# A change to a kernel

A Trainium2 kernel in raw Bass. Each change is traced through the code before it is run; then its result is given, and at the end why.

## The inputs

From the reference program:

~~~python
D_MODEL = 2048
BATCH = 1
SEQ = 256
DEPTH = 2
N_EVEN = (DEPTH + 1) // 2
N_ODD = DEPTH // 2
RMS_EPS = 1e-6
HG_HEADS = 8
HG_KDIM = 128
HG_VDIM = D_MODEL // 2 // HG_HEADS
HG_CHUNK = 64
HG_K_TOTAL = HG_HEADS * HG_KDIM
HG_V_TOTAL = HG_HEADS * HG_VDIM
SB_HEADS = 8
SB_HEAD_DIM = D_MODEL // 2 // SB_HEADS
SB_BLOCK = 128
SB_TOTAL = SB_HEADS * SB_HEAD_DIM
AB_SIZES = (HG_K_TOTAL, HG_K_TOTAL, HG_V_TOTAL, HG_V_TOTAL, SB_TOTAL, SB_TOTAL, SB_TOTAL)
AB_IN_DIM = sum(AB_SIZES)
AB_SPLITS = tuple(int(v) for v in np.cumsum(AB_SIZES)[:-1])
MIX_WIDTH = HG_V_TOTAL + SB_TOTAL
POOL_WINDOWS = (2, 4, 8, 16)
N_POOL_GROUPS = len(POOL_WINDOWS)
POOL_GROUP = D_MODEL // N_POOL_GROUPS
FFN_HIDDEN = -(-8 * D_MODEL // (3 * 256)) * 256
kernel_name = 'hgrn2_stickbreak_pool_hybrid'
_drawn_inputs = setup_inputs
def setup_inputs(seed: int = 0) -> dict:
    key = jax.random.key(seed)
    ks = jax.random.split(key, 14)
    f32 = jnp.float32
    nrm = lambda k, shape, fan_in: jax.random.normal(k, shape, f32) * (fan_in ** -0.5)
    return {
        'x': jax.random.normal(ks[0], (BATCH, SEQ, D_MODEL), f32),
        'mix_norm': 1.0 + 0.02 * jax.random.normal(ks[1], (DEPTH, D_MODEL), f32),
        'ffn_norm': 1.0 + 0.02 * jax.random.normal(ks[2], (DEPTH, D_MODEL), f32),
        'final_norm': 1.0 + 0.02 * jax.random.normal(ks[3], (D_MODEL,), f32),
        'ab_w_in': nrm(ks[4], (N_EVEN, D_MODEL, AB_IN_DIM), D_MODEL),
        'lb_logits': 0.1 * jax.random.normal(ks[5], (N_EVEN + 1, HG_K_TOTAL), f32),
        'hg_out_norm': 1.0 + 0.02 * jax.random.normal(ks[6], (N_EVEN, HG_VDIM), f32),
        'ab_w_out': nrm(ks[7], (N_EVEN, MIX_WIDTH, D_MODEL), MIX_WIDTH),
        'pool_w': nrm(ks[8], (N_ODD, N_POOL_GROUPS, POOL_GROUP, POOL_GROUP), POOL_GROUP),
        'pool_scale': 1.0 + 0.02 * jax.random.normal(ks[9], (N_ODD, D_MODEL), f32),
        'ffn_w_gate': nrm(ks[10], (DEPTH, D_MODEL, FFN_HIDDEN), D_MODEL),
        'ffn_w_up': nrm(ks[11], (DEPTH, D_MODEL, FFN_HIDDEN), D_MODEL),
        'ffn_w_down': nrm(ks[12], (DEPTH, FFN_HIDDEN, D_MODEL), FFN_HIDDEN),
    }
def setup_inputs(seed=0):
    import zlib
    import numpy as np
    out = dict(_drawn_inputs(seed))
    spreads = {}
    factors = {'mix_norm': 2.741,
     'ffn_norm': 3.272,
     'final_norm': 2.939,
     'lb_logits': 8.0,
     'hg_out_norm': 6.301,
     'pool_scale': 4.78}
    for name, (base, spread) in spreads.items():
        noise = np.random.default_rng([zlib.crc32(name.encode()), seed]).standard_normal(out[name].shape)
        drawn = base * np.exp(spread * noise) if base else spread * noise
        out[name] = __import__('jax').numpy.asarray(drawn.astype(out[name].dtype))
    for name, factor in factors.items():
        out[name] = (out[name] * factor).astype(out[name].dtype)
    return out
~~~

## The kernel

This version passes the check below. Parts that the changes do not touch are left out, as marked.

~~~python
from contextlib import ExitStack, contextmanager
import concourse.bass as bass
from concourse import mybir
F32 = mybir.dt.float32
F32R = mybir.dt.float32r
U32 = mybir.dt.uint32
ALU = mybir.AluOpType
ACT = mybir.ActivationFunctionType
AX = mybir.AxisListType
P = 128
TOKENS = 256
D = 2048
DT = D // P
FFN = 5632
HEADS = 8
PAIRS = HEADS // 2
EPS = 1e-6
RING = 4
COLS = 256
DEPTH = 8
SLOT = DEPTH * COLS
QA, FA, IA, GA, QB, KB, VB = (1024 * n for n in range(7))
UNITS = (4, 4, 3)
WIDE = 512
WINDOWS = (2, 4, 8, 16)
GROUPS = len(WINDOWS)
SPILL = 16
HG_LINKS = 30
LEVELS = 7
S_V, J_V = (0, 12), (0, 5)
S_QK, J_QK = (4, 8, 16, 20), (1, 3, 6, 8)
HG_SLOTS, HG_JOBS = 8, 4
S_HG, J_HG = 24, 10
X_HG = 2 * PAIRS
S_OUTB, J_OUTB = S_HG + HG_SLOTS * PAIRS, J_HG + HG_JOBS * PAIRS
S_OUTA, J_OUTA = S_OUTB + 8, J_OUTB + 4
UNIT_ALL = sum(UNITS)
FFN_SLOTS = 8 * UNIT_ALL + 4 * UNIT_ALL
FFN_JOBS = 2 * UNIT_ALL + 4 * len(UNITS)
S_FFN0, J_FFN0 = S_OUTA + 8, J_OUTA + 4
S_POOL, J_POOL = S_FFN0 + FFN_SLOTS, J_FFN0 + FFN_JOBS
S_FFN1, J_FFN1 = S_POOL + GROUPS, J_POOL + GROUPS
SLOTS, JOBS = S_FFN1 + FFN_SLOTS, J_FFN1 + FFN_JOBS
T_OUT, T_H0 = 0, 4
T_POOL = T_H0 + UNIT_ALL
T_MIX = T_POOL + 4
T_H1 = T_MIX + 4
T_HIDDEN = (T_H0, T_H1)
N_MIX0, N_FFN0, N_MIX1, N_FFN1, N_FINAL = range(5)
V_MIX, V_FFN, V_LB, V_HGN, V_ALL = 0, 32, 64, 80, 81
def ffn_groups(s0, j0):
    out, u = [], 0
    for n in UNITS:
        out.append((s0, j0, u, n))
        s0, j0, u = s0 + 12 * n, j0 + 2 * n + 4, u + n
    return out
class Count:
    def __init__(self, base, stride=0, i=0):
        self.base, self.stride, self.i = base, stride, i
    def __add__(self, k):
        return Count(self.base + k, self.stride, self.i)
    def times(self, k):
        return Count(self.base * k, self.stride * k, self.i)
    def lap(self):
        return Count(self.base // RING, self.stride // RING, self.i)
    @property
    def place(self):
        assert self.stride % RING == 0
        return self.base % RING
    @property
    def parity(self):
        assert self.stride % 2 == 0
        return self.base % 2
    @property
    def value(self):
        return self.base + self.i * self.stride if self.stride else self.base
def need(eng, semaphore, count):
    v = count.value if isinstance(count, Count) else count
    if not (isinstance(v, int) and v <= 0):
        eng.wait_ge(semaphore, v)
class Chain:
    def __init__(self, eng, sem):
        self.eng, self.sem, self.base, self.n, self.used = eng, sem, 0, 0, 0
    def link(self, ins):
        ins.then_inc(self.sem, 1)
        self.n += 1
    def settle(self):
        self.eng.wait_ge(self.sem, self.base + self.n)
    @contextmanager
    def loop(self, first, end, per):
        start = self.base + self.n
        with self.eng.Fori(first, end) as i:
            self.base, self.n = i * per + (start - first * per), 0
            yield i
            assert self.n == per, f"{self.n} links in a loop's body"
        self.base, self.n = start + (end - first) * per, 0
def one(tile):
    v = tile.value if isinstance(tile, Count) else tile
    return slice(v, v + 1) if isinstance(v, int) else bass.ds(v, 1)
def both(tile):
    v = tile.value
    return slice(v, v + 2) if isinstance(v, int) else bass.ds(v, 2)
def tiles_of(p):
    return both(p.times(2))
def trunk(nc, x, mix_norm, ffn_norm, final_norm, ab_w_in, lb_logits, hg_out_norm, ab_w_out,
          pool_w, pool_scale, w_gate, w_up, w_down, out):
    with ExitStack() as ctx:
        def sb(name, shape, dt=F32):
            return ctx.enter_context(nc.sbuf_tensor(name, shape, dt))
        def sem(name):
            return ctx.enter_context(nc.semaphore(name))
        def semaphores(name, n):
            return [sem(f"{name}{i}") for i in range(n)]
# ... lines 114 to 119 left out
        ident = sb("ident", [P, P])
        ones = sb("ones", [P, P])
        vecs = sb("vecs", [P, V_ALL])
        vrows = sb("vrows", [P, P])
# ... lines 124 to 135 left out
        def pair(a):
            return work[:, a:a + 512].rearrange("p (c t) -> p c t", c=2)
# ... lines 138 to 160 left out
        main = ctx.enter_context(nc.psum_tensor("main", [P, 4, 512], F32))
        aux = ctx.enter_context(nc.psum_tensor("aux", [P, 4, 512], F32))
        def start_bank(n):
            return (main if n < 4 else aux)[:, n % 4, :].rearrange("p (c t) -> p c t", c=2)
        def bank(job):
            return main[:, 2 * job.parity:2 * job.parity + 2, :]
# ... lines 167 to 174 left out
        vec_T = sem("vec_T")
        vecs_ready = sem("vecs_ready")
        lb_diff = sem("lb_diff")
        lb_ready = sem("lb_ready")
        h_hi = sem("h_hi")
# ... lines 180 to 191 left out
        row_rstd = sem("row_rstd")
# ... lines 193 to 196 left out
        h_ready = sem("h_ready")
# ... lines 198 to 210 left out
        w_T = sem("w_T")
        sb_pv = sem("sb_pv")
        z_done = sem("z_done")
        level_done = sem("level_done")
        diag_done = sem("diag_done")
        hg_pv = sem("hg_pv")
        hg_mean = sem("hg_mean")
        out_stored = sem("out_stored")
        dve_chain = sem("dve_chain")
        vec_loaded = sem("vec_loaded")
        pool_chain = sem("pool_chain")
        turned = sem("turned")
        turn_hi = sem("turn_hi")
        turn_taken = sem("turn_taken")
        sq_done = sem("sq_done")
        row_sum = sem("row_sum")
        gate_sig = sem("gate_sig")
        hid_made = sem("hid_made")
        x_mixed = sem("x_mixed")
# ... lines 230 to 237 left out
        def _(sp):
            x_rows = x[0].rearrange("(h p) d -> p h d", p=P)
            def load_x(c):
                sp.dma_start(xn[:, :, WIDE * c:WIDE * (c + 1)], x_rows[:, :, WIDE * c:WIDE * (c + 1)]
                             ).then_inc(x_loaded[c], 16)
            def load(s, src, depth):
                need(sp, lo_ready, s + (1 - RING))
                size = depth * src.shape[-1]
                dst = raw[:, s.place, 0:size].rearrange("p (k c) -> p k c", k=depth)
                sp.dma_start(dst, src).then_inc(raw_loaded[s.place], 16)
            def block_rows(w, row, depth, col):
                return w[row:row + depth * P, bass.ds(col, COLS)].rearrange("(k p) c -> p k c", p=P)
            def wide_rows(w, row, col, depth=4):
                return w[row:row + depth * P, col:col + WIDE].rearrange("(k p) c -> p k c", p=P)
            def first_half(a):
                return raw[:, 0, 1024 * a:1024 * (a + 1)].rearrange("p (k c) -> p k c", k=2)
            load_x(0)
            sp.dma_start(first_half(0), wide_rows(ab_w_in[0], 0, VB, 2)).then_inc(raw_first, 16)
            load_x(1)
            sp.dma_start(first_half(1), wide_rows(ab_w_in[0], 2 * P, VB, 2)).then_inc(raw_loaded[0], 16)
            load(Count(1), wide_rows(ab_w_in[0], WIDE, VB), 4)
            for k in (2, 3):
                load_x(k)
                load(Count(k), wide_rows(ab_w_in[0], WIDE * k, VB), 4)
            for v in range(2):
                if v == 1:
                    for k in range(4):
                        load(Count(S_V[v] + k), wide_rows(ab_w_in[0], WIDE * k, VB + WIDE * v), 4)
                for p in (2 * v, 2 * v + 1):
                    for n, part in enumerate((QB, KB)):
                        for half in range(2):
                            load(Count(S_QK[p] + 2 * n + half),
                                 block_rows(ab_w_in[0], 1024 * half, DEPTH, part + COLS * p), DEPTH)
            with sp.Fori(1, PAIRS + 1) as p:
                for n, part in enumerate((FA, QA, IA, GA)):
                    for half in range(2):
                        load(Count(S_HG + 2 * n + half - HG_SLOTS, HG_SLOTS, p),
                             block_rows(ab_w_in[0], 1024 * half, DEPTH, p * COLS + (part - COLS)), DEPTH)
            for s0, row in ((S_OUTB, 1024), (S_OUTA, 0)):
                for m in range(4):
                    for i in range(2):
                        load(Count(s0 + 2 * m + i), wide_rows(ab_w_out[0], row + WIDE * i, WIDE * m), 4)
            sp.wait_ge(hg_out, PAIRS)
            sp.dma_start(across, pool_scale[0].partition_broadcast(P)).then_inc(scale_loaded, 16)
            for layer, s_ffn in enumerate((S_FFN0, S_FFN1)):
                if layer == 1:
                    for g in range(GROUPS):
                        load(Count(S_POOL + g), pool_w[0, g].rearrange("(k p) c -> p k c", p=P), 4)
                for s0, j0, u0, n in ffn_groups(s_ffn, 0):
# ... lines 287 to 295 left out
                    if layer == 1 and u0 == 0:
                        sp.wait_ge(job_emptied, J_POOL + GROUPS)
                        sp.dma_start(across, final_norm.partition_broadcast(P)).then_inc(final_loaded, 16)
            for h in range(2):
                for n, (a, b) in enumerate(((0, 3 * WIDE), (3 * WIDE, D))):
                    sp.wait_ge(out_scaled[2 * h + n], 1)
                    sp.dma_start(out[0, h * P:(h + 1) * P, a:b], xn[:, h, a:b]).then_inc(out_stored, 16)
            sp.wait_ge(out_stored, 4 * 16)
        @block.gpsimd
        def _(pool):
# ... lines 306 to 356 left out
            for g in range(GROUPS):
                for at, width in tiles:
                    m = window[:, g, at:at + P]
                    nc.gpsimd.tensor_tensor(m, m, ident[:], ALU.subtract).then_inc(windows_made, 1)
        @block.scalar
        def _(sc):
            def copy(out_, in_):
                return nc.scalar.copy(out_, in_)
            def split(s):
                need(sc, raw_loaded[s.place], (s.lap() + 1).times(16))
                need(sc, slot_used, s + (1 - RING))
                copy(hi[:, s.place, :], raw[:, s.place, :]).then_inc(hi_ready, 1)
            def take_cross(s, job):
                need(sc, slot_used, s + 1)
                need(sc, job_emptied, job)
                copy(cross[:], bank(job)[:, :, TOKENS:]).then_inc(cross_ready, 1)
            def sigmoid(out_, in_, scale=1.0):
                return nc.scalar.activation(out_, in_, ACT.Sigmoid, scale=scale)
            def root(out_, in_, scale):
                return nc.scalar.activation(out_, in_, ACT.Sqrt, bias=eps[:, 0:1], scale=scale)
            for src, at, n in ((mix_norm.rearrange("l (t p) -> (l t) p", p=P), V_MIX, 32),
                               (ffn_norm.rearrange("l (t p) -> (l t) p", p=P), V_FFN, 32),
                               (lb_logits.rearrange("l (t p) -> (l t) p", p=P), V_LB, 16),
                               (hg_out_norm, V_HGN, 1)):
                sc.dma_start(vrows[at:at + n, :], src).then_inc(vec_loaded, 16)
            sc.wait_ge(vec_T, 1)
            copy(vecs[:], aux[:, 3, 0:V_ALL]).then_inc(vecs_ready, 1)
            sc.wait_ge(vecs_ready, 1)
            def h_hi_of(c):
                sc.wait_ge(x_T, c + 1)
                for d in range(4):
                    ins = nc.scalar.mul(act[:, 4 * c + d, 0, :], start_bank(2 * c + d // 2)[:, d % 2, :],
                                        vecs[:, V_MIX + 4 * c + d:V_MIX + 4 * c + d + 1])
                ins.then_inc(h_hi, 1)
            h_hi_of(0)
            sc.wait_ge(raw_first, 16)
            copy(hi[:, 0, 0:1024], raw[:, 0, 0:1024]).then_inc(hi_first, 1)
            h_hi_of(1)
            sc.wait_ge(raw_loaded[0], 16)
            copy(hi[:, 0, 1024:], raw[:, 0, 1024:]).then_inc(hi_ready, 1)
            split(Count(1))
            h_hi_of(2)
            split(Count(2))
            h_hi_of(3)
            split(Count(3))
            for h in range(2):
                if h == 0:
                    for c in range(4):
                        sc.wait_ge(x_loaded[c], 16)
                else:
                    sc.wait_ge(row_sq, 1)
                nc.scalar.activation(junk, xn[:, h, :], ACT.Square, accum_out=rows[:, h:h + 1]).then_inc(row_sq, 1)
            sc.wait_ge(ident_made, 1)
            sc.wait_ge(row_sq, 2)
            root(rows, rows, 1.0 / D).then_inc(row_rms, 1)
            sc.wait_ge(lb_diff, 1)
            sigmoid(lbs[:, 0, :], lbs[:, 1, :]).then_inc(lb_ready, 1)
            def sb_after(s):
                for p in range(PAIRS):
                    done = S_QK[p] + 4
                    if s == done:
                        if p == 0:
                            sc.wait_ge(pads_made, 1)
                            sc.wait_ge(z_scale_made, 2)
                        sc.wait_ge(z_done, p + 1)
                        sigmoid(sg2[:, :, 0:P], aux[:, 1:3, 0:P], z_scale[:, 0, 0:1])
                        sigmoid(sg2[:, :, P + 1:W2 - 1], aux[:, 1:3, P:3 * P], z_scale[:, 0, 1:2])
                        sigmoid(kp2[:, :, 0:P], aux[:, 1:3, 0:P], z_scale[:, 1, 0:1])
                        sigmoid(kp2[:, :, P + 1:W2 - 1], aux[:, 1:3, P:3 * P], z_scale[:, 1, 1:2]).then_inc(sb_sig, 1)
                    if s == done + 2:
                        sc.wait_ge(w_T, p + 1)
                        copy(att_sb, aux[:, 1:3, 0:3 * P]).then_inc(wt_ready, 1)
                    if s == done + 3:
                        sc.wait_ge(sb_pv, p + 1)
                        copy(mid[:, 8 + 2 * p:10 + 2 * p, 0, :], aux[:, 3, :].rearrange("p (h t) -> p h t", h=2)
                             ).then_inc(sb_hi, 1)
            for v in range(2):
                for c in range(4):
                    split(Count(S_V[v] + c + RING))
                    sb_after(S_V[v] + c)
                for p in (2 * v, 2 * v + 1):
                    for j in range(4):
                        s = S_QK[p] + j
                        if j % 2:
                            take_cross(Count(s), Count(J_QK[p] + j // 2))
                        split(Count(s + RING))
                        sb_after(s)
            def hg_own(p, j):
# ... lines 445 to 457 left out
            def hg_last(p, j):
                if j == 0:
                    need(sc, level_done, p.times(LEVELS + 1) + (LEVELS + 1))
                    copy(att_cross, aux[:, 2, 0:2 * P].rearrange("p (h t) -> p h t", h=2)).then_inc(cross_att, 1)
                if j == 1:
                    need(sc, hg_pv, p + 1)
# ... lines 464 to 468 left out
                if j == 3:
                    need(sc, hg_o, p + 1)
                    copy(mid[:, tiles_of(p), 0, :], xl[0]).then_inc(hg_hi, 1)
            for j in range(HG_SLOTS):
                hg_own(Count(0), j)
# ... lines 474 to 478 left out
            def take_hi(k, dst, gain):
                sc.wait_ge(turned, k + 1)
                if gain is None:
                    copy(dst, aux[:, 2:4, :].rearrange("p b (d t) -> p (b d) t", t=TOKENS)).then_inc(turn_hi, 1)
                    return
                for d in range(4):
                    ins = nc.scalar.mul(dst[:, d, :], aux[:, 2 + d // 2, (d % 2) * TOKENS:(d % 2 + 1) * TOKENS],
                                        vecs[:, gain + d:gain + d + 1])
                ins.then_inc(turn_hi, 1)
            def take_hidden(layer, u, u_local):
                take_hi(T_HIDDEN[layer] + u, mid[:, 4 * u_local:4 * u_local + 4, 0, :], None)
            def take_x(k, m, gain):
                take_hi(k, act[:, 4 * m:4 * m + 4, 0, :], gain + 4 * m)
            def square(norm, m):
                for h in range(2):
                    need(sc, sq_done, 8 * (norm - 1) + 2 * m + h)
                    nc.scalar.activation(squares, xn[:, h, WIDE * m:WIDE * (m + 1)], ACT.Square,
                                         accum_out=ssq[:, h, m:m + 1]).then_inc(sq_done, 1)
            def row_root(norm):
                sc.wait_ge(row_sum, norm)
                root(norms[:, norm, :], norms[:, norm, :], 1.0 / D).then_inc(row_rms, 1)
# ... lines 500 to 509 left out
            def gate_root(s, job, u):
                sc.wait_ge(slot_used, s + 1)
                for h in range(2):
                    norm = N_FFN0 if job < J_FFN1 else N_FFN1
                    sigmoid(sig[:, h, :], bank(Count(job))[:, h, :], norms[:, norm, h:h + 1]).then_inc(gate_sig, 1)
            for layer, (s_ffn, j_ffn) in enumerate(((S_FFN0, J_FFN0), (S_FFN1, J_FFN1))):
# ... lines 516 to 526 left out
                for g, (s0, j0, u0, n) in enumerate(ffn_groups(s_ffn, j_ffn)):
                    for i in range(n):
                        first = u0 + i == 0
                        for b in range(8):
                            s = s0 + 8 * i + b
                            if b == 3:
                                if first:
                                    sc.wait_ge(row_rstd, 2 * layer + 2)
                                gate_root(s, j0 + 2 * i, u0 + i)
                            split(Count(s + RING))
# ... lines 537 to 561 left out
            row_root(N_FINAL)
            sc.wait_ge(row_rstd, N_FINAL + 1)
            sc.wait_ge(x_gained, 3)
            nc.scalar.mul(xn[:, 1, 0:3 * WIDE], xn[:, 1, 0:3 * WIDE],
                          norms[:, N_FINAL, 1:2]).then_inc(out_scaled[2], 1)
        @block.vector
        def _(ve):
            V = nc.vector
            chain = Chain(ve, dve_chain)
            def mul(out_, a, b):
                return V.tensor_tensor(out_, a, b, ALU.mult)
            def split(s):
                need(ve, hi_ready, s + 1)
                V.tensor_tensor(lo[:, s.place, :], raw[:, s.place, :], hi[:, s.place, :].bitcast(F32),
                                ALU.subtract).then_inc(lo_ready, 1)
            def empty(out_, s, job, crosses):
                need(ve, cross_ready, crosses + 1)
                V.tensor_tensor(out_, bank(job)[:, :, 0:TOKENS], cross[:], ALU.add).then_inc(job_emptied, 1)
            def divide(a, job):
                need(ve, job_emptied, job + 1)
                mul(a, a, rstd2).then_inc(divided, 1)
            def add_residual(s, job, m):
                need(ve, slot_used, s + 1)
                xs = xn[:, :, WIDE * m:WIDE * (m + 1)]
                V.tensor_tensor(xs, xs, bank(job), ALU.add).then_inc(job_emptied, 1)
            def h_lo(c):
                ve.wait_ge(h_hi, c + 1)
                for d in range(4):
                    ins = V.scalar_tensor_tensor(act[:, 4 * c + d, 1, :], start_bank(2 * c + d // 2)[:, d % 2, :],
                                                 vecs[:, V_MIX + 4 * c + d:V_MIX + 4 * c + d + 1],
                                                 act[:, 4 * c + d, 0, :].bitcast(F32), ALU.mult, ALU.subtract)
                    if d < 3:
                        chain.link(ins)
                ins.then_inc(h_ready, 1)
            h_lo(0)
            ve.wait_ge(hi_first, 1)
            V.tensor_tensor(lo[:, 0, 0:1024], raw[:, 0, 0:1024], hi[:, 0, 0:1024].bitcast(F32),
                            ALU.subtract).then_inc(lo_first, 1)
            h_lo(1)
            ve.wait_ge(hi_ready, 1)
            V.tensor_tensor(lo[:, 0, 1024:], raw[:, 0, 1024:], hi[:, 0, 1024:].bitcast(F32),
                            ALU.subtract).then_inc(lo_ready, 1)
            split(Count(1))
            h_lo(2)
            split(Count(2))
            h_lo(3)
            split(Count(3))
            V.tensor_tensor(lbs[:, 1, :], vecs[:, V_LB:V_LB + HEADS], vecs[:, V_LB + HEADS:V_LB + 2 * HEADS],
                            ALU.subtract).then_inc(lb_diff, 1)
            ve.wait_ge(row_rms, 1)
            V.reciprocal(rows, rows).then_inc(row_rstd, 1)
            ve.wait_ge(row_rstd, 1)
            for h in range(2):
                V.tensor_scalar(diag[:, h, :], ident[:], rows[:, h:h + 1], None, ALU.mult).then_inc(diag_ready, 1)
            for n, sign in enumerate((1.0, -1.0)):
                V.tensor_scalar(z_scale[:, n, :], rows, sign * float(P) ** -0.5, None, ALU.mult
                                ).then_inc(z_scale_made, 1)
            def sb_after(s):
                for p in range(PAIRS):
                    done = S_QK[p] + 4
                    if s == done:
                        ve.wait_ge(sb_sig, p + 1)
                        for at in (0, P + 1 + P):
                            a, b = kp2[:, :, at:at + P], sg2[:, :, at:at + P]
                            chain.link(V.tensor_tensor(a, a, tri[:, 1:2, :].to_broadcast((P, 2, P)), ALU.max))
                            chain.link(V.tensor_tensor(b, b, tri[:, 0:1, :].to_broadcast((P, 2, P)), ALU.mult))
                        chain.settle()
                        chain.link(V.tensor_tensor_scan(cum[:, ::-1], kp[:, ::-1], reset[:, ::-1], 0.0,
                                                        ALU.mult, ALU.add))
                        chain.settle()
                        mul(sg[:, 0:2 * W2 - 1], sg[:, 0:2 * W2 - 1], cum[:, 1:2 * W2]).then_inc(w_ready, 1)
                    if s == done + 3:
                        ve.wait_ge(sb_hi, p + 1)
                        V.tensor_tensor(mid[:, 8 + 2 * p:10 + 2 * p, 1, :],
                                        aux[:, 3, :].rearrange("p (h t) -> p h t", h=2),
                                        mid[:, 8 + 2 * p:10 + 2 * p, 0, :].bitcast(F32), ALU.subtract).then_inc(sb_out, 1)
            def keep_values(dst, s, job, width):
                need(ve, slot_used, s + 1)
                for n in range(2):
                    ins = V.tensor_scalar(dst[:, :, n, :],
                                          bank(job)[:, n, 0:width].rearrange("p (h v) -> p h v", v=P),
                                          rows[:, n:n + 1], None, ALU.mult)
                    if n == 0:
                        chain.link(ins)
                ins.then_inc(job_emptied, 1)
            for v in range(2):
                for c in range(4):
                    s = S_V[v] + c
                    if c == 3:
                        ve.wait_ge(row_rstd, 1)
                        need(ve, sb_pv, 2 * v)
                        keep_values(values, Count(s), Count(J_V[v]), WIDE)
                    split(Count(s + RING))
                    sb_after(s)
                for p in (2 * v, 2 * v + 1):
                    for j in range(4):
                        s = S_QK[p] + j
                        job, crosses = Count(J_QK[p] + j // 2), Count(2 * p + j // 2)
                        if j == 1:
                            need(ve, z_done, p)
                            empty(q, Count(s), job, crosses)
                        if j == 3:
                            if p == 0:
                                ve.wait_ge(rstd_bc, 1)
                                chain.link(V.tensor_copy(rstd[:], aux[:, 3, 0:TOKENS]))
                                ve.wait_ge(lb_ready, 1)
                                chain.link(V.tensor_scalar(lbs[:, 1, :], lbs[:, 0, :], -1.0, 1.0, ALU.mult, ALU.add))
                                chain.settle()
                            empty(k, Count(s), job, crosses)
# ... lines 671 to 673 left out
            def halves(a, lv):
                return a.rearrange("p h (n two j) -> p (h n) two j", two=2, j=1 << lv)
            def level(p, lv):
                h, n = 1 << lv, TOKENS >> lv
                X, Q, K, A, B = (halves(a, lv) for a in (xl[lv % 2], q, k, pre, suf))
                need(ve, level_done, p.times(LEVELS + 1) + (lv - 1))
                chain.link(mul(X[:, :, 0, :], K[:, :, 0, :], B[:, :, 0, :]))
                if lv > 0:
                    chain.settle()
                mul(X[:, :, 1, :], Q[:, :, 1, :], A[:, :, 1, :]).then_inc(x_level, 1)
                if lv > 1:
                    keep_level(lv - 2)
# ... lines 686 to 690 left out
            def keep_level(lv):
                h = 1 << lv
                o = att_own.rearrange("p g (n two j) -> p g n two j", two=2, j=h)[:, :, :, 1, :]
                m = lmask[:, lv:lv + 1, :].rearrange("p a (n j) -> p a n j", j=h).to_broadcast((P, 4, 64 // h, h))
                d = aux[:, 1 + lv % 2, 0:4 * 64].rearrange("p (g n j) -> p g n j", g=4, j=h)
                V.copy_predicated(o, m.bitcast(U32), d).then_inc(level_kept, 1)
            def hg_own(p, j):
                s, job = p.times(HG_SLOTS) + (S_HG + j), p.times(HG_JOBS) + (J_HG + j // 2)
                if j == 1:
# ... lines 700 to 710 left out
                    chain.settle()
                    V.tensor_scalar(k, pre, -1.0, 1.0, ALU.mult, ALU.add).then_inc(f_ready, 1)
                elif j == 3:
                    empty(xl[1], s, job, p.times(3) + (X_HG + 1))
# ... lines 715 to 719 left out
                    need(ve, q_sig, p + 1)
                    mul(q, q, xl[1]).then_inc(q_ready, 1)
                    need(ve, q_ready, p + 1)
                elif j == 5:
# ... lines 724 to 734 left out
                elif j == 7:
# ... lines 736 to 740 left out
                    need(ve, g_sig, p + 1)
                    mul(gate, gate, vT).then_inc(g_ready, 1)
                elif j == 4:
                    need(ve, f_ready, p + 1)
# ... lines 745 to 755 left out
            def hg_last(p, j):
# ... lines 757 to 771 left out
                if j == 3:
                    need(ve, hg_hi, p + 1)
                    V.tensor_tensor(mid[:, tiles_of(p), 1, :], xl[0], mid[:, tiles_of(p), 0, :].bitcast(F32),
                                    ALU.subtract).then_inc(hg_out, 1)
            for j in range(HG_SLOTS):
                hg_own(Count(0), j)
# ... lines 778 to 785 left out
            def take_lo(k, dst, gain):
                ve.wait_ge(turn_hi, k + 1)
                if gain is None:
                    V.tensor_tensor(dst[:, :, 1, :], aux[:, 2:4, :].rearrange("p b (d t) -> p (b d) t", t=TOKENS),
                                    dst[:, :, 0, :].bitcast(F32), ALU.subtract).then_inc(turn_taken, 1)
                    return
                for d in range(4):
# ... lines 793 to 799 left out
            def take_hidden(layer, u, u_local):
                take_lo(T_HIDDEN[layer] + u, mid[:, 4 * u_local:4 * u_local + 4, :, :], None)
            def take_x(k, m, gain):
                take_lo(k, act[:, 4 * m:4 * m + 4, :, :], gain + 4 * m)
            def sum_rows(norm):
                ve.wait_ge(sq_done, 8 * norm)
                V.tensor_reduce(norms[:, norm, :], ssq[:], AX.X, ALU.add).then_inc(row_sum, 1)
            def invert(norm):
                ve.wait_ge(row_rms, norm + 1)
                V.reciprocal(norms[:, norm, :], norms[:, norm, :]).then_inc(row_rstd, 1)
            def gate_out(job, u, norm):
                for h in range(2):
                    ve.wait_ge(gate_sig, 2 * u + h + 1)
                    ins = V.scalar_tensor_tensor(hid[:, h, :], bank(job)[:, h, :], norms[:, norm, h:h + 1],
                                                 sig[:, h, :], ALU.mult, ALU.mult)
                    if h == 0:
                        chain.link(ins)
                ins.then_inc(job_emptied, 1)
            def up_out(s, job, norm):
                need(ve, slot_used, s + 1)
                need(ve, job_emptied, job)
                chain.settle()
                for h in range(2):
                    ins = V.scalar_tensor_tensor(hid[:, h, :], bank(job)[:, h, :], norms[:, norm, h:h + 1],
                                                 hid[:, h, :], ALU.mult, ALU.mult)
                    if h == 0:
                        chain.link(ins)
                ins.then_inc(job_emptied, 1)
            def keep_z(g):
                s, job = Count(S_POOL + g), Count(J_POOL + g)
                need(ve, slot_used, s + 1)
                need(ve, mix_done, g - 1)
                for h in range(2):
                    ins = V.scalar_tensor_tensor(zt[g % 2][:, h, :], bank(job)[:, h, :],
                                                 norms[:, N_MIX1, h:h + 1], across[:, WIDE * g:WIDE * (g + 1)],
                                                 ALU.mult, ALU.mult)
                    if h == 0:
                        chain.link(ins)
                ins.then_inc(job_emptied, 1)
            def mix_in(g):
                ve.wait_ge(mix_done, g + 1)
                xs = xn[:, :, WIDE * g:WIDE * (g + 1)]
                V.tensor_tensor(xs, xs, aux[:, 0:2, :], ALU.add).then_inc(x_mixed, 1)
# ... lines 843 to 857 left out
            for layer, (s_ffn, j_ffn) in enumerate(((S_FFN0, J_FFN0), (S_FFN1, J_FFN1))):
                norm = (N_FFN0, N_FFN1)[layer]
                if layer == 1:
                    ve.wait_ge(scale_loaded, 16)
                    for g in range(GROUPS):
# ... lines 863 to 868 left out
                        else:
                            sum_rows(N_MIX1)
                            invert(N_MIX1)
                            ve.wait_ge(row_rstd, N_MIX1 + 1)
                            keep_z(g)
                            split(Count(S_POOL + g + RING))
                            take_x(T_POOL + 3, 3, V_MIX + DT)
                for g, (s0, j0, u0, n) in enumerate(ffn_groups(s_ffn, j_ffn)):
                    for i in range(n):
                        first = u0 + i == 0
                        for b in range(8):
                            s = s0 + 8 * i + b
                            if b == 3:
                                if first:
                                    invert(norm)
                                    ve.wait_ge(row_rstd, norm + 1)
                                gate_out(Count(j0 + 2 * i), UNIT_ALL * layer + u0 + i, norm)
                            if b == 7:
# ... lines 887 to 921 left out
            invert(N_FINAL)
            ve.wait_ge(row_rstd, N_FINAL + 1)
            ve.wait_ge(x_gained, 3)
            chain.settle()
            V.tensor_scalar(xn[:, 0, 0:3 * WIDE], xn[:, 0, 0:3 * WIDE], norms[:, N_FINAL, 0:1], None,
                            ALU.mult).then_inc(out_scaled[0], 1)
            ve.wait_ge(job_emptied, JOBS)
            for h in range(2):
                xs = xn[:, h, 3 * WIDE:]
                V.scalar_tensor_tensor(xs, xs, norms[:, N_FINAL, h:h + 1], across[:, 3 * WIDE:],
                                       ALU.mult, ALU.mult).then_inc(out_scaled[2 * h + 1], 1)
        @block.tensor
        def _(pe):
            mm = nc.tensor.matmul
            def slot(s, job, rhs, k0, depth, first, last):
                if first:
                    need(pe, job_emptied, job + (-1))
                need(pe, lo_ready, s + 1)
                for c in range(2):
                    for n in range(depth):
                        at = n * COLS + c * P
                        mm(bank(job)[:, c, :], hi[:, s.place, at:at + P], rhs[:, k0 + n, :, :],
                           start=(first and n == 0), stop=False)
                        ins = mm(bank(job)[:, c, TOKENS:], lo[:, s.place, at:at + P], rhs[:, k0 + n, 0, :],
                                 start=False, stop=(last and n == depth - 1))
                ins.then_inc(slot_used, 1)
            def turn(out_, in_):
                return nc.tensor.transpose(out_, in_, ident[:])
            def turn_x(c):
                pe.wait_ge(x_loaded[c], 16)
                for d in range(4):
                    for h in range(2):
                        ins = turn(start_bank(2 * c + d // 2)[:, d % 2, h * P:(h + 1) * P],
                                   xn[:, h, (4 * c + d) * P:(4 * c + d + 1) * P])
                ins.then_inc(x_T, 1)
            def weigh(o, v0, v1, a00, a01, a11):
                mm(o[:, 0:P], v0, a00, start=True, stop=False)
                mm(o[:, P:2 * P], v0, a01, start=False, stop=False)
                return mm(o[:, P:2 * P], v1, a11, start=False, stop=True)
            def sb_after(s):
                for p in range(PAIRS):
                    done = S_QK[p] + 4
                    if s == done:
                        pe.wait_ge(divided, p + 1)
                        for h in range(2):
                            mm(aux[:, 1 + h, 0:P], q[:, h, 0:P], k[:, h, 0:P], start=True, stop=True)
                            ins = mm(aux[:, 1 + h, P:3 * P], q[:, h, P:], k[:, h, :], start=True, stop=True)
                        ins.then_inc(z_done, 1)
                    if s == done + 2:
                        pe.wait_ge(w_ready, p + 1)
                        for h in range(2):
                            for n, at in enumerate((0, P + 1, 2 * P + 1)):
                                ins = turn(aux[:, 1 + h, n * P:(n + 1) * P], sg2[:, h, at:at + P])
                        ins.then_inc(w_T, 1)
                    if s == done + 3:
                        pe.wait_ge(wt_ready, p + 1)
                        pe.wait_ge(job_emptied, J_V[p // 2] + 1)
                        need(pe, sb_out, p)
                        for h in range(2):
                            v0, v1 = (values[:, 2 * (p % 2) + h, n, :] for n in range(2))
                            ins = weigh(aux[:, 3, h * TOKENS:(h + 1) * TOKENS], v0, v1,
                                        *(att[:, h, n, :] for n in range(3)))
                        ins.then_inc(sb_pv, 1)
            def wide(s, job, lhs, k0, first, last):
                if first:
                    need(pe, job_emptied, job - 1)
                pe.wait_ge(hi_ready, s + 1)
                at = s % RING
                for c in range(2):
                    for h in range(2):
                        o = bank(Count(job))[:, h, :]
                        for n in range(4):
                            w_hi = hi[:, at, n * WIDE:(n + 1) * WIDE]
                            mm(o, lhs[:, k0 + n, c, h * P:(h + 1) * P], w_hi,
                               start=(first and c == 0 and n == 0), stop=False)
                pe.wait_ge(lo_ready, s + 1)
                for h in range(2):
                    o = bank(Count(job))[:, h, :]
                    for n in range(4):
                        w_lo = lo[:, at, n * WIDE:(n + 1) * WIDE]
                        ins = mm(o, lhs[:, k0 + n, 0, h * P:(h + 1) * P], w_lo, start=False,
                                 stop=(last and n == 3))
                ins.then_inc(slot_used, 1)
            def wide_tiles(s, job, lhs, k0, tiles):
                at = s % RING
                for n in tiles:
                    w_hi, w_lo = (a[:, at, n * WIDE:(n + 1) * WIDE] for a in (hi, lo))
                    for h in range(2):
                        o = bank(Count(job))[:, h, :]
                        t_hi, t_lo = (lhs[:, k0 + n, c, h * P:(h + 1) * P] for c in range(2))
                        mm(o, t_hi, w_hi, start=(n == 0), stop=False)
                        mm(o, t_hi, w_lo, start=False, stop=False)
                        ins = mm(o, t_lo, w_hi, start=False, stop=False)
                return ins
            def natural(s, job, k0, first, last):
# ... lines 1017 to 1019 left out
                for n in range(DEPTH):
                    w_hi, w_lo = (a[:, s.place, n * COLS:(n + 1) * COLS] for a in (hi, lo))
                    for h in range(2):
                        o = bank(job)[:, h, 0:COLS]
                        t_hi, t_lo = (act[:, k0 + n, c, h * P:(h + 1) * P] for c in range(2))
                        mm(o, t_hi, w_hi, start=(first and n == 0), stop=False)
                        mm(o, t_hi, w_lo, start=False, stop=False)
                        ins = mm(o, t_lo, w_hi, start=False, stop=(last and n == DEPTH - 1))
                ins.then_inc(slot_used, 1)
            pe.wait_ge(ident_made, 1)
            turn_x(0)
            pe.wait_ge(vec_loaded, 4 * 16)
            nc.tensor.transpose(aux[:, 3, 0:V_ALL], vrows[0:V_ALL, :], ident[0:V_ALL, 0:V_ALL]).then_inc(vec_T, 1)
            turn_x(1)
            for v in range(2):
                for c in range(4):
                    s = S_V[v] + c
                    if s == 0:
                        pe.wait_ge(h_ready, 1)
                        pe.wait_ge(lo_first, 1)
                        wide_tiles(0, 0, act, 0, (0, 1))
                        pe.wait_ge(lo_ready, 1)
                        wide_tiles(0, 0, act, 0, (2, 3)).then_inc(slot_used, 1)
                    else:
                        if v == 0:
                            pe.wait_ge(h_ready, c + 1)
                        wide(s, J_V[v], act, 4 * c, c == 0, c == 3)
                    if s == 0:
                        turn_x(2)
                    if s == 1:
                        pe.wait_ge(vecs_ready, 1)
                        turn_x(3)
                    sb_after(s)
                for p in (2 * v, 2 * v + 1):
                    for j in range(4):
                        slot(Count(S_QK[p] + j), Count(J_QK[p] + j // 2), act, DEPTH * (j % 2), DEPTH,
                             j % 2 == 0, j % 2 == 1)
                        if p == 0 and j == 0:
                            pe.wait_ge(diag_ready, 2)
                            mm(aux[:, 3, 0:TOKENS], ones[:], diag.rearrange("p h t -> p (h t)"), start=True, stop=True
                               ).then_inc(rstd_bc, 1)
                        sb_after(S_QK[p] + j)
            def level(p, lv):
# ... lines 1063 to 1066 left out
                X = xl[lv % 2]
# ... lines 1068 to 1125 left out
            pe.wait_ge(sb_out, PAIRS)
            def turn_wide(k, src):
                need(pe, turn_taken, k)
                for d in range(4):
                    for h in range(2):
                        at = (d % 2) * TOKENS + h * P
                        ins = turn(aux[:, 2 + d // 2, at:at + P], src[:, h, d * P:(d + 1) * P])
                ins.then_inc(turned, 1)
            def turn_hidden(layer, u, job):
                pe.wait_ge(job_emptied, job + 1)
                turn_wide(T_HIDDEN[layer] + u, hid)
            def turn_xn(k, m):
                turn_wide(k, xn[:, :, WIDE * m:WIDE * (m + 1)])
            def mix(g):
                if g == 0:
                    pe.wait_ge(windows_made, 2 * GROUPS)
                pe.wait_ge(job_emptied, J_POOL + g + 1)
                need(pe, x_mixed, g)
                Z = zt[g % 2]
                mm(aux[:, 0, :], window[:, g, 0:P], Z[:, 0, :], start=True, stop=True)
                mm(aux[:, 1, :], window[:, g, 2 * P:], Z[:, 1, :], start=True, stop=False)
                mm(aux[:, 1, :], window[:, g, P:2 * P], Z[:, 0, :], start=False, stop=True).then_inc(mix_done, 1)
# ... lines 1148 to 1199 left out
_INS = ["x", "mix_norm", "ffn_norm", "final_norm", "ab_w_in", "lb_logits", "hg_out_norm", "ab_w_out",
        "pool_w", "pool_scale", "ffn_w_gate", "ffn_w_up", "ffn_w_down"]
def kernel(**inputs):
# ... lines 1203 to 1207 left out
    for name in _INS:
        a = np.ascontiguousarray(inputs[name])
        arrays[f"in_{name}"] = a
        args.append(nc.dram_tensor(f"in_{name}", a.shape, mybir.dt.from_np(a.dtype), kind="ExternalInput").ap())
    args.append(nc.dram_tensor("out_0", (1, TOKENS, D), F32, kind="ExternalOutput").ap())
# ... lines 1213 to 1215 left out
~~~

## The check

Each version is built for the chip and then run in the instruction-level simulator with its race detector on. The run must end, and the outputs must be finite and agree with the reference within bounds. A version can fail by a data race, a semaphore race, a deadlock, NaN or inf, wrong values, a read of memory that it has not written, or a refusal by the build. The simulator fills memory that was never written with NaN and refuses most reads of bytes that still belong to an earlier tile.

## Change 1, to the kernel above

~~~diff
--- before.py
+++ after.py
@@ -217,6 +217,7 @@
         hg_mean = sem("hg_mean")
         out_stored = sem("out_stored")
         dve_chain = sem("dve_chain")
+        mix_loaded = sem("mix_loaded")
         vec_loaded = sem("vec_loaded")
         pool_chain = sem("pool_chain")
         turned = sem("turned")
@@ -251,6 +252,8 @@
                 return w[row:row + depth * P, col:col + WIDE].rearrange("(k p) c -> p k c", p=P)
             def first_half(a):
                 return raw[:, 0, 1024 * a:1024 * (a + 1)].rearrange("p (k c) -> p k c", k=2)
+            sp.dma_start(vrows[V_MIX:V_MIX + 32, :], mix_norm.rearrange("l (t p) -> (l t) p", p=P)
+                         ).then_inc(mix_loaded, 16)
             load_x(0)
             sp.dma_start(first_half(0), wide_rows(ab_w_in[0], 0, VB, 2)).then_inc(raw_first, 16)
             load_x(1)
@@ -374,20 +377,18 @@
                 return nc.scalar.activation(out_, in_, ACT.Sigmoid, scale=scale)
             def root(out_, in_, scale):
                 return nc.scalar.activation(out_, in_, ACT.Sqrt, bias=eps[:, 0:1], scale=scale)
-            for src, at, n in ((mix_norm.rearrange("l (t p) -> (l t) p", p=P), V_MIX, 32),
-                               (ffn_norm.rearrange("l (t p) -> (l t) p", p=P), V_FFN, 32),
+            for src, at, n in ((ffn_norm.rearrange("l (t p) -> (l t) p", p=P), V_FFN, 32),
                                (lb_logits.rearrange("l (t p) -> (l t) p", p=P), V_LB, 16),
                                (hg_out_norm, V_HGN, 1)):
                 sc.dma_start(vrows[at:at + n, :], src).then_inc(vec_loaded, 16)
             sc.wait_ge(vec_T, 1)
-            copy(vecs[:], aux[:, 3, 0:V_ALL]).then_inc(vecs_ready, 1)
+            copy(vecs[:, 0:V_FFN], aux[:, 2, 0:V_FFN]).then_inc(vecs_ready, 1)
             sc.wait_ge(vecs_ready, 1)
             def h_hi_of(c):
                 sc.wait_ge(x_T, c + 1)
                 for d in range(4):
-                    ins = nc.scalar.mul(act[:, 4 * c + d, 0, :], start_bank(2 * c + d // 2)[:, d % 2, :],
-                                        vecs[:, V_MIX + 4 * c + d:V_MIX + 4 * c + d + 1])
-                ins.then_inc(h_hi, 1)
+                    nc.scalar.mul(act[:, 4 * c + d, 0, :], start_bank(2 * c + d // 2)[:, d % 2, :],
+                                  vecs[:, V_MIX + 4 * c + d:V_MIX + 4 * c + d + 1]).then_inc(h_hi, 1)
             h_hi_of(0)
             sc.wait_ge(raw_first, 16)
             copy(hi[:, 0, 0:1024], raw[:, 0, 0:1024]).then_inc(hi_first, 1)
@@ -395,10 +396,13 @@
             sc.wait_ge(raw_loaded[0], 16)
             copy(hi[:, 0, 1024:], raw[:, 0, 1024:]).then_inc(hi_ready, 1)
             split(Count(1))
+            sc.wait_ge(vec_T, 2)
+            copy(vecs[:, V_FFN:], aux[:, 3, V_FFN:V_ALL]).then_inc(vecs_ready, 1)
             h_hi_of(2)
             split(Count(2))
             h_hi_of(3)
             split(Count(3))
+            split(Count(4))
             for h in range(2):
                 if h == 0:
                     for c in range(4):
@@ -406,6 +410,7 @@
                 else:
                     sc.wait_ge(row_sq, 1)
                 nc.scalar.activation(junk, xn[:, h, :], ACT.Square, accum_out=rows[:, h:h + 1]).then_inc(row_sq, 1)
+                split(Count(5 + h))
             sc.wait_ge(ident_made, 1)
             sc.wait_ge(row_sq, 2)
             root(rows, rows, 1.0 / D).then_inc(row_rms, 1)
@@ -432,7 +437,8 @@
                              ).then_inc(sb_hi, 1)
             for v in range(2):
                 for c in range(4):
-                    split(Count(S_V[v] + c + RING))
+                    if v == 1 or c == 3:
+                        split(Count(S_V[v] + c + RING))
                     sb_after(S_V[v] + c)
                 for p in (2 * v, 2 * v + 1):
                     for j in range(4):
@@ -585,14 +591,12 @@
                 xs = xn[:, :, WIDE * m:WIDE * (m + 1)]
                 V.tensor_tensor(xs, xs, bank(job), ALU.add).then_inc(job_emptied, 1)
             def h_lo(c):
-                ve.wait_ge(h_hi, c + 1)
                 for d in range(4):
-                    ins = V.scalar_tensor_tensor(act[:, 4 * c + d, 1, :], start_bank(2 * c + d // 2)[:, d % 2, :],
-                                                 vecs[:, V_MIX + 4 * c + d:V_MIX + 4 * c + d + 1],
-                                                 act[:, 4 * c + d, 0, :].bitcast(F32), ALU.mult, ALU.subtract)
-                    if d < 3:
-                        chain.link(ins)
-                ins.then_inc(h_ready, 1)
+                    ve.wait_ge(h_hi, 4 * c + 2 * (d // 2) + 2)
+                    V.scalar_tensor_tensor(act[:, 4 * c + d, 1, :], start_bank(2 * c + d // 2)[:, d % 2, :],
+                                           vecs[:, V_MIX + 4 * c + d:V_MIX + 4 * c + d + 1],
+                                           act[:, 4 * c + d, 0, :].bitcast(F32), ALU.mult, ALU.subtract
+                                           ).then_inc(h_ready, 1)
             h_lo(0)
             ve.wait_ge(hi_first, 1)
             V.tensor_tensor(lo[:, 0, 0:1024], raw[:, 0, 0:1024], hi[:, 0, 0:1024].bitcast(F32),
@@ -606,6 +610,9 @@
             split(Count(2))
             h_lo(3)
             split(Count(3))
+            split(Count(4))
+            split(Count(5))
+            ve.wait_ge(vecs_ready, 2)
             V.tensor_tensor(lbs[:, 1, :], vecs[:, V_LB:V_LB + HEADS], vecs[:, V_LB + HEADS:V_LB + 2 * HEADS],
                             ALU.subtract).then_inc(lb_diff, 1)
             ve.wait_ge(row_rms, 1)
@@ -647,11 +654,13 @@
             for v in range(2):
                 for c in range(4):
                     s = S_V[v] + c
+                    if v == 1 or c == 2:
+                        split(Count(s + RING))
                     if c == 3:
-                        ve.wait_ge(row_rstd, 1)
                         need(ve, sb_pv, 2 * v)
                         keep_values(values, Count(s), Count(J_V[v]), WIDE)
-                    split(Count(s + RING))
+                        if v == 0:
+                            split(Count(s + RING))
                     sb_after(s)
                 for p in (2 * v, 2 * v + 1):
                     for j in range(4):
@@ -1027,27 +1036,30 @@
                         ins = mm(o, t_lo, w_hi, start=False, stop=(last and n == DEPTH - 1))
                 ins.then_inc(slot_used, 1)
             pe.wait_ge(ident_made, 1)
+            pe.wait_ge(mix_loaded, 16)
+            nc.tensor.transpose(aux[:, 2, 0:V_FFN], vrows[0:V_FFN, :], ident[0:V_FFN, 0:V_FFN]).then_inc(vec_T, 1)
             turn_x(0)
-            pe.wait_ge(vec_loaded, 4 * 16)
+            turn_x(1)
+            pe.wait_ge(vec_loaded, 3 * 16)
             nc.tensor.transpose(aux[:, 3, 0:V_ALL], vrows[0:V_ALL, :], ident[0:V_ALL, 0:V_ALL]).then_inc(vec_T, 1)
-            turn_x(1)
             for v in range(2):
                 for c in range(4):
                     s = S_V[v] + c
                     if s == 0:
-                        pe.wait_ge(h_ready, 1)
                         pe.wait_ge(lo_first, 1)
+                        pe.wait_ge(h_ready, 2)
                         wide_tiles(0, 0, act, 0, (0, 1))
+                        pe.wait_ge(vecs_ready, 1)
+                        turn_x(2)
+                        pe.wait_ge(h_ready, 4)
                         pe.wait_ge(lo_ready, 1)
                         wide_tiles(0, 0, act, 0, (2, 3)).then_inc(slot_used, 1)
                     else:
                         if v == 0:
-                            pe.wait_ge(h_ready, c + 1)
+                            pe.wait_ge(h_ready, 4 * (c + 1))
                         wide(s, J_V[v], act, 4 * c, c == 0, c == 3)
                     if s == 0:
-                        turn_x(2)
-                    if s == 1:
-                        pe.wait_ge(vecs_ready, 1)
+                        pe.wait_ge(vecs_ready, 2)
                         turn_x(3)
                     sb_after(s)
                 for p in (2 * v, 2 * v + 1):
~~~

### Trace

1. Hunks in order.
- New semaphore `mix_loaded`.
- SP: a DMA of `mix_norm` into `vrows[0:32]`, +16 on `mix_loaded`, ahead of `load_x(0)`.
- ACT: three DMAs remain on `vec_loaded` (48). The first copy takes `vecs[:, 0:32]` from `aux[:, 2, 0:32]`. `h_hi` rises once per tile.
- ACT: `vec_T >= 2`, then `vecs[:, 32:81]` from `aux[:, 3, 32:81]`, giving `vecs_ready` = 2. `split(4)` is added, with `split(5)` and `split(6)` behind the squares.
- ACT v-loop: the split is skipped for v=0, c=0..2.
- DVE `h_lo`: waits `h_hi >= 4c+2(d//2)+2`, raises `h_ready` per tile, and makes no chain links.
- DVE: `split(4)`, `split(5)` and `vecs_ready >= 2` come before `lbs`.
- DVE v-loop: splits are moved and one `row_rstd` wait is removed.
- PE: a transpose into `aux[:, 2]` is added, the `aux[:, 3]` transpose moves behind `turn_x(1)`, the `h_ready` counts change, and `turn_x(2)` moves between the two `wide_tiles` calls.

2. Banks. `start_bank(n)` is `main` bank n for n<4 and `aux` bank n-4 otherwise.
- `turn_x(0)` writes main 0,1, `turn_x(1)` main 2,3, `turn_x(2)` aux 0,1 and `turn_x(3)` aux 2,3.
- Job 0 has parity 0, so `bank` gives main 0,1, with h=0 in bank 0 and h=1 in bank 1.
- `start_bank(0)` holds tiles d=0,1 of chunk 0. `start_bank(1)` holds d=2,3.

3. First transpose. It reads `vrows[0:32]` after `mix_loaded >= 16`, the full count of a single DMA. `V_FFN` = 32, so rows and columns match. ACT copies after `vec_T >= 1`. Does `turn_x(3)` overwrite aux 2 or 3 under a copy? It waits `vecs_ready >= 2`. Both increments come from ACT copies, so 2 needs both, and both banks are released.

4. Second transpose. It reads `vrows[0:81]` after `vec_loaded >= 48`, the sum of all three DMAs, and the earlier `mix_loaded` wait covers rows 0..31. ACT reads aux 3 after `vec_T >= 2`. DVE reads `vecs[:, 64:80]` after `vecs_ready >= 2`. The later ACT reads of `V_FFN` columns lie far downstream of waits that pass through DVE, and some of those lines are left out.

5. `h_lo(0)` against ACT on one bank.
- d=0,1 wait `h_hi >= 2` and read main 0, while ACT's d=2,3 read main 1, a different bank.
- d=2,3 wait `h_hi >= 4`, which needs all four muls.
- For c=3 the waits are 14, 14, 16, 16, and the total is 16.

ACT waited `vecs_ready >= 1` before any mul, so DVE's read of `vecs[:, 0:16]` is ordered through `h_hi`. ACT and DVE never share a bank here.

6. `wide_tiles(0, 0, act, 0, (0, 1))` against `h_lo(0)`. PE waits `lo_first >= 1` and `h_ready >= 2`. Inside, `for h in range(2): o = bank(Count(job))[:, h, :]` writes main 0 and main 1 already for n=0, with `start=True`. `h_ready >= 2` covers only d=0,1. Can PE overwrite main 1 while DVE's d=2,3 still read the transposed x there?
- The other wait decides. DVE's order is `h_lo(0)` d=0..3, then `ve.wait_ge(hi_first, 1)`, then the subtract with `.then_inc(lo_first, 1)`.
- That subtract stands behind the d=2,3 reads on the same queue. The Trainium skill, "PSUM — Partial Sum Buffer", states that the ScalarE and VectorE queues are strict FIFO and that an increment attached to an engine instruction fires on its completion.
- The Trainium skill, "VectorE: DVE Perf Modes", says the next operation does not start until the pipe of the previous one has emptied. Its warning concerns stale read-after-write data. The hazard here is write-after-read: the earlier PSUM reads have entered the pipe before the later subtract completes.
- ACT's reads of main 1 are covered explicitly, because d=2 waited `h_hi >= 4` before the subtract was issued.

On the hardware `lo_first` therefore closes the gap. No semaphore names the completion of d=2,3 directly at this point, so the closure rests on engine order.

7. Does step 6 rest on a removed link? In the old code d=0..2 raised `dve_chain` and only d=3 raised `h_ready`. PE waited on d=3 alone and never on `dve_chain`, so a later DVE completion covered earlier DVE instructions in the same way. This supports the FIFO argument of step 6 but does not replace it. The chain count drops by 12 links. `Chain` derives its values from `link` calls, so each `settle` stays consistent.

8. Operands for tiles (0,1) are `act` tiles 0,1 in both halves, ready at `h_ready >= 2`, and `hi/lo[:, 0, 0:1024]`, ready at `lo_first`. Tiles (2,3) wait `h_ready >= 4` and `lo_ready >= 1`. `turn_x(2)` between them writes aux 0,1, other banks, so the written-bits of main 0,1 stay intact. Transposes 2 and 3 only wait on `x_loaded`. For s=1..3 the waits on `h_ready` are 8, 12, 16, which match the end of each chunk. Job 1 writes main 2,3 long after `h_ready` = 16.

9. Start-up progress.
- PE after `turn_x(1)` needs the ACT DMAs, issued first. `lo_ready >= 1` comes from DVE after `h_lo(1)`, which needs `h_hi` = 8 and so `x_T` = 2.
- PE then waits `vecs_ready >= 2`. ACT reaches that copy after `split(1)`, which needs `raw_loaded[1] >= 16` and no `slot_used`.
- `h_hi_of(2)` needs `x_T` = 3 and `h_hi_of(3)` needs 4. Both turns precede `wide(1)`.

Nothing in this chain waits backwards.

10. Split order. ACT runs 1..4, 5, 6, 7 (c=3), then 8 from s=4. DVE runs 1..5, 6 (c=2), 7 (c=3, after `keep_values`), and for v=1 it runs 16..19 once each. Every slot is split once and in order.
- ACT `split(4)` needs `slot_used >= 1`, `split(5)` needs 2 and `split(6)` needs 3. These come from `wide(1)` and `wide(2)`, which need only `h_ready` <= 12 and `lo_ready` <= 3.
- The loads of slots 4..6 need `lo_ready >= 1..3`.
- DVE `split(5)` needs `hi_ready >= 6`, raised after the first square, which waits only on `x_loaded`.
- `row_rms` follows ACT `split(6)`, which does not need DVE's `split(6)`.

11. v=1, c=3: DVE `split(19)` now precedes `keep_values`. It needs ACT `split(19)`, which needs `slot_used >= 16`, raised by `wide(15)`. That in turn needs `lo_ready >= 16`, given at s=11. ACT's `sb_after(14)` needs `w_T` = 2, which needs `w_ready` from DVE's `sb_after(12)`, earlier in DVE's order. The load of slot 19 needs `lo_ready >= 16`. `sb_pv >= 2` comes from PE's `sb_after(15)` and needs `wt_ready` = 2, `job_emptied >= 1` and `sb_out >= 1`, all earlier. The cycle does not form.

12. Removed `ve.wait_ge(row_rstd, 1)`. The same wait stands right after the reciprocal, so `keep_values` reads finished `rows`. DVE's writes to `lo` places are ordered against PE through `hi_ready`, since ACT waited on `slot_used`.

13. Weighing. The counts agree, no cycle appears, every new read has a writer, and the operands are legal. The riskiest access is PE's write to main 1 in `wide_tiles(0, 0, act, 0, (0, 1))` against `h_lo(0)` d=2,3. It is closed by `pe.wait_ge(lo_first, 1)`, whose increment follows those reads on DVE. A data race would be the failure if the detector did not accept that order. The forecast is a pass.

Verdict before the run: it passes the check (chance of passing: 80 in 100).

### Result

The version passed the check. It also gave the right result on a Trainium2 chip.

## Why change 1 passed

A near version failed with a data race:

~~~text
PsumBankConflict: PSUM bank conflict (core 0): DVE READ(main) and the earlier Activation READ(main) both use PSUM bank 0, partitions 0-31, and nothing orders them: the earlier instruction is Activation instruction #6 and engine DVE is only synchronized with Activation instructions through #5.
Prior Instruction I-861 : ACT Activation out=[dt.float32r@act_set+512:[[8192, 128], [1, 256]]] in=[dt.float32@main_set+256:[[2048, 128], [1, 256]], 0, dt.float32@vecs_set+1:[[81, 128], [1, 1]], 0] func=ActivationFunctionType.Identity  update:S[h_hi]++1
[cut]
~~~

From that version to this one:

~~~diff
--- before.py
+++ after.py
@@ -593,5 +593,5 @@
             def h_lo(c):
                 for d in range(4):
-                    ve.wait_ge(h_hi, 4 * c + d + 1)
+                    ve.wait_ge(h_hi, 4 * c + 2 * (d // 2) + 2)
                     V.scalar_tensor_tensor(act[:, 4 * c + d, 1, :], start_bank(2 * c + d // 2)[:, d % 2, :],
                                            vecs[:, V_MIX + 4 * c + d:V_MIX + 4 * c + d + 1],
~~~

`start_bank(2 * c + d // 2)[:, d % 2, :]` puts two tiles in one PSUM bank. For c=0, d=0,1 fill `main` bank 0 at columns 0 and 256. The change raises `h_hi` per tile, so VectorE can start while ScalarE still reads the chunk.

The deciding rule is in the Trainium skill, "PSUM — Partial Sum Buffer": two engines on one bank and quadrant collide, even read against read and at disjoint columns. The message applies the same rule.

In the near version, `4 * c + d + 1` lets d=0 start at `h_hi` = 1. The prior instruction I-861 reads `main_set+256` with `vecs_set+1` and writes `act_set+512`, so it is ScalarE's d=1 mul. The VectorE instruction is not printed. It is likely d=0 of `h_lo(0)`, ordered only behind #5, likely the d=0 mul.

`ve.wait_ge(h_hi, 4 * c + 2 * (d // 2) + 2)` gives 2, 2, 4, 4 for c=0 and 14, 14, 16, 16 for c=3. VectorE therefore enters a bank only after both ScalarE reads of it have completed.

The same reads in the kernel before the change were protected by one `h_hi` increment after all four muls, awaited by `ve.wait_ge(h_hi, c + 1)`.

The trace in hindsight. Step 5 decided it, by testing `h_hi >= 2` against banks rather than tiles. Step 13 ranked the `lo_first` order as riskiest; the detector accepted that order, which settles that doubt for the check.

False steps:
- Step 6, "does not start until the pipe of the previous one has emptied": the cited page adds that a next operation that is not held starts earlier, and these VectorE operands all start in the first quadrant, so nothing holds the subtract. The closure rests on the in-order queue alone.
- Step 8, "only wait on `x_loaded`": `turn_x(2)` also follows `vecs_ready >= 1`, and `turn_x(3)` follows `vecs_ready >= 2`.
- Step 10, "These come from `wide(1)` and `wide(2)`": `slot_used` = 1 comes from the second `wide_tiles` call; only 2 and 3 come from those.
- Step 10, "need only": `wide(1)` and `wide(2)` also wait on `hi_ready`, at 2 and 3.

VectorE's splits 8 to 15 in steps 10 and 11, its `sb_out` increment at s=11 in step 11, and step 4's later reads, rested on left-out lines.

To carry over. When a semaphore guarding PSUM reads by two engines goes from one increment per chunk to one per tile, map each tile to its bank. Check that the second engine's wait covers all of the first engine's reads of that bank, not just the matching tile.
